# A change to a kernel

A Trainium2 kernel in raw Bass. Each change is traced through the code before it is run; then its result is given, and at the end why.

## The inputs

From the reference program:

~~~python
D_MODEL = 1024
BATCH = 1
SEQ = 512
DEPTH = 1
NORM_EPS = 1e-6
N_MOD = 6
RW_HEADS = 8
RW_HEAD_DIM = 64
RW_WIDTH = RW_HEADS * RW_HEAD_DIM
RW_DECAY_LORA = 64
RW_AAA_LORA = 64
RW_GATE_LORA = 128
RW_GN_EPS = 64e-5
RW_COLS = 3 * RW_WIDTH + RW_DECAY_LORA + RW_AAA_LORA + RW_GATE_LORA
NSA_HEADS = 8
NSA_KV_GROUPS = 2
NSA_HPG = NSA_HEADS // NSA_KV_GROUPS
NSA_HEAD_DIM = 64
NSA_WIDTH = NSA_HEADS * NSA_HEAD_DIM
NSA_KV_WIDTH = NSA_KV_GROUPS * NSA_HEAD_DIM
NSA_N_BRANCH = 3
NSA_COLS = NSA_WIDTH + 6 * NSA_KV_WIDTH + NSA_N_BRANCH * NSA_HEADS
CMP_LEN = 32
CMP_STRIDE = 16
CMP_RATIO = CMP_LEN // CMP_STRIDE
CMP_HIDDEN = 256
SEL_BLK = 64
SEL_RATIO = SEL_BLK // CMP_STRIDE
SEL_TOPN = 16
WINDOW = 512
Q_BLK = 128
ROPE_THETA = 10000.0
MASK_NEG = -1e30
SEL_FORCE = 1e9
N_BRANCHES = 2
MERGE_COLS = N_BRANCHES * D_MODEL
IN_COLS = RW_COLS + NSA_COLS + MERGE_COLS
N_EXPERT_GROUPS = 4
EXPERTS_PER_GROUP = 8
N_EXPERTS = N_EXPERT_GROUPS * EXPERTS_PER_GROUP
~~~

The reference program's inputs, by name, type and shape:

~~~text
x: float32 [1, 512, 1024]
c: float32 [1, 1024]
w_ada: float32 [1, 1024, 6144]
b_ada: float32 [1, 6144]
norm_mix_g: float32 [1, 1024]
w_in: float32 [1, 1024, 5144]
rwkv_mu: float32 [1, 1792]
rwkv_w0: float32 [1, 512]
rwkv_w2: float32 [1, 64, 512]
rwkv_a0: float32 [1, 512]
rwkv_a2: float32 [1, 64, 512]
rwkv_g2: float32 [1, 128, 512]
rwkv_kk: float32 [1, 512]
rwkv_ka: float32 [1, 512]
rwkv_rk: float32 [1, 8, 64]
rwkv_ln_w: float32 [1, 512]
rwkv_ln_b: float32 [1, 512]
cmp_pe_k: float32 [1, 32, 64]
cmp_w1_k: float32 [1, 2048, 256]
cmp_w2_k: float32 [1, 256, 64]
cmp_pe_v: float32 [1, 32, 64]
cmp_w1_v: float32 [1, 2048, 256]
cmp_w2_v: float32 [1, 256, 64]
p_rwkv: float32 [1, 512, 1024]
p_nsa: float32 [1, 512, 1024]
w_out: float32 [1, 1024, 1024]
norm_ffn_g: float32 [1, 1024]
w_router_grp: float32 [1, 1024, 4]
b_router_grp: float32 [1, 4]
w_router_exp: float32 [1, 1024, 32]
b_router_exp: float32 [1, 32]
moe_w_gate: float32 [1, 32, 1024, 512]
moe_w_up: float32 [1, 32, 1024, 512]
moe_w_down: float32 [1, 32, 512, 1024]
norm_final_g: float32 [1024]
~~~

## The kernel

This version passes the check below. Parts that the changes do not touch are left out, as marked.

~~~python
from contextlib import ExitStack
import numpy as np
import concourse.bass as bass
from concourse import mybir
P = 128
D = 1024
T = 512
NT = T // P
KD = D // P
RW = 512
HEADS = 8
HD = 64
CT = RW // P
RW_COLS = 3 * RW + 64 + 64 + 128
ZT_TILES = RW_COLS // P
# ... lines 16 to 19 left out
E = 32
EG = 8
NG = 4
EH = 512
HALF = P // 2
NPAIR = E // 2
OVER = 2 * T // HALF - 1
NBLK = NPAIR + OVER
R = 9
# ... lines 29 to 35 left out
I32 = mybir.dt.int32
# ... lines 37 to 40 left out
def constants():
# ... lines 42 to 59 left out
    half = HD // 2
# ... lines 61 to 68 left out
    seen = np.concatenate([end, [T]])[None, :] <= np.arange(T)[:, None]
# ... lines 70 to 78 left out
    parts["tile_down"] = np.broadcast_to(NT - np.tile(np.arange(NT), 2), (P, 2 * NT))
    parts["entry_down"] = np.broadcast_to(2 * NT - np.arange(2 * NT), (P, 2 * NT))
    late = lambda k: 2 if k == "headspread" else 1 if k.startswith("lvl") else 0
    at, cols, n, common = {}, [], 0, 0
# ... lines 83 to 125 left out
def build(nc, A, out):
# ... lines 127 to 131 left out
    total, arrived, fills, turn_of = [0] * R, [], [0] * R, []
# ... lines 133 to 139 left out
    with ExitStack() as top:
        stage_sems = []
        def sem(name):
            stage_sems.append(nc.alloc_semaphore(name))
            return stage_sems[-1]
# ... lines 145 to 148 left out
        def alloc(ctx, name, shape, dt=F32):
            return ctx.enter_context(nc.sbuf_tensor(name, shape, dt))
# ... lines 151 to 159 left out
        ps = top.enter_context(nc.psum_tensor("ps", [P, 8, 512], F32))
# ... lines 161 to 163 left out
        y_dram = nc.dram_tensor("y_dram", [2 * T, D], F32).ap()
        def C(name):
            a, b = at[name]
            return cst[:, a:b]
        unit_in = [nc.alloc_semaphore(f"unit_in{s}") for s in range(R)]
        unit_free = [nc.alloc_semaphore(f"unit_free{s}") for s in range(R)]
        s_const = sem("s_const")
        s_part = [sem(f"s_part{n}") for n in range(2 * FRONT)]
# ... lines 172 to 175 left out
        def need(eng, name):
            n = index[name]
            eng.wait_ge(unit_in[where[n]], arrived[n])
        def give_back(eng, name):
            eng.sem_inc(unit_free[where[index[name]]], 1)
        def load_units(eng, first, last):
            for n in range(first, last):
                if turn_of[n]:
                    eng.wait_ge(unit_free[where[n]], turn_of[n])
# ... lines 185 to 194 left out
        class Chain:
            def __init__(self, eng, s):
                self.eng, self.s, self.n = eng, s, 0
            def __call__(self, ins):
                self.n += 1
                ins.then_inc(self.s, 1)
                self.eng.wait_ge(self.s, self.n)
        mixers = top.enter_context(ExitStack())
        zrT = alloc(mixers, "zrT", [P, ZT_TILES, T])
# ... lines 204 to 241 left out
        vrep = alloc(stage1, "vrep", [P, 512])
# ... lines 243 to 261 left out
        rT, kT_, vT = zrT[:, 0:4, :], zrT[:, 4:8, :], zrT[:, 8:12, :]
        DK = -float(np.exp(-0.5))
        def chunks(ap):
            return ap.rearrange("p (c t) -> p c t", c=NT)
        s_c, s_h, s_small = sem("s_c"), sem("s_h"), sem("s_small")
        s_csig, s_dve, s_bf, s_par, s_parT = sem("s_csig"), sem("s_dve"), sem("s_bf"), sem("s_par"), sem("s_parT")
        s_acc, s_modp, s_mod, s_zp, s_ze, s_zbz, s_shift = (sem(f"s_{x}") for x in
# ... lines 269 to 274 stand in the diff
            sem(f"w_{n}") for n in "ld th kk sq ss lp e rk use b A rn pool job jobA jobD".split())
        junk1 = ps[:, 6:8, :].rearrange("p b n -> p (b n)")
        s_ak, s_pk, s_csil = sem("s_ak"), sem("s_pk"), sem("s_csil")
        acc1 = early[:, 0:2 * D]
        x_sq, x_ms, x_rt, x_rs, x_sc, x_T, x_ev, s_u1 = (sem(f"x_{n}") for n in "sq ms rt rs sc T ev u1".split())
        xss, xms, xrt, xrs = (n1s[:, n, :] for n in range(4))
        ztiles = [("T", f"zr{t // 4}", t, P * (t % 4)) for t in range(ZT_TILES)]
        ztiles += [("q", "q", i, 0) for i in range(NT)]
        ztiles += [("T", "kcvc", ZT_TILES + t, P * t) for t in range(2)]
# ... lines 284 to 309 left out
        with nc.Block() as block:
# ... lines 311 to 328 left out
            def _(pool):
# ... lines 330 to 335 left out
                row = 0
                for name in ("rwkv_mu", "rwkv_w0", "rwkv_a0", "rwkv_kk", "rwkv_ka"):
                    v = A[name].rearrange("a (t p) -> (a t) p", p=P)
                    pool.dma_start(parr[row:row + v.shape[0], :], v).then_inc(s_par, 16)
# ... lines 340 to 356 left out
                pool.memset(vrep[:, :], 0.0).then_inc(c_v0, 1)
                pool.memset(kcT[:, :], 0.0).then_inc(c_v0, 1)
                pool.memset(zb[:, :, 0:1], 0.0).then_inc(s_zbz, 1)
# ... lines 360 to 365 stand in the diff
                    pool.wait_ge(w_rk, c + 1)
                    link(pool.tensor_tensor(av[:, :], kkn[:, c, :], av[:, :], ALU.mult))
                    pool.wait_ge(w_e, 3 * (c + 1))
                    pool.wait_ge(w_A, c + 1)
                    pool.tensor_tensor(bt[:, c, :], av[:, :], eis[c % 2][:, :], ALU.mult).then_inc(w_b, 1)
                for i in range(NT):
                    pool.wait_ge(s_ze, 21 + i)
                    for b in range(2):
                        k = kv[:, i, 256 * b:256 * b + 128].rearrange("p (h d) -> p h d", d=32)
                        kh = kv[:, i, 256 * b:256 * b + 128].rearrange("p (g c d) -> p g c d", c=2, d=32)
                        t, s_ = (rope_k[:, x_, :].rearrange("p (h d) -> p h d", d=32) for x_ in range(2))
# ... lines 377 to 386 left out
                for n in range(2):
# ... lines 388 to 394 left out
                    pool.sem_inc(c_blk, 1)
                pool.wait_ge(c_ld, 96)
            @block.scalar
            def _(act):
# ... lines 399 to 419 left out
                for n, (kind, _, i, _) in enumerate(ztiles):
# ... lines 421 to 457 left out
                    if n == 13:
                        act.wait_ge(s_shift, 13)
                        act.activation(zrT[0:HD, 12, :], zrT[0:HD, 12, :], ACT.Tanh).then_inc(w_th, 1)
                    if n == 14:
                        act.wait_ge(s_shift, 14)
                        act.activation(zrT[:, 13, :], zrT[:, 13, :], ACT.Sigmoid).then_inc(w_th, 1)
# ... lines 464 to 494 left out
                for n in range(2):
                    act.wait_ge(c_g1, n + 1)
                    act.activation(h2, h1, ACT.Tanh, scale=float(np.sqrt(2 / np.pi))).then_inc(c_th, 1)
            @block.vector
            def _(dve):
# ... lines 500 to 502 left out
                dve.sem_inc(s_csil, 1)
                def ada(u):
# ... lines 505 to 513 left out
                    dve.sem_inc(s_acc, 1)
                for k in range(KD):
# ... lines 516 to 524 left out
                    if k == 1:
# ... lines 526 to 528 left out
                        dve.reciprocal(xrs, xrt).then_inc(x_rs, 1)
                dve.wait_ge(s_ak, KD)
                dve.sem_inc(s_acc, 4)
# ... lines 532 to 539 left out
                dve.sem_inc(s_mod, 4)
# ... lines 541 to 546 left out
                def scan_and_key(c):
# ... lines 548 to 557 left out
                    dve.sem_inc(w_lp, 1)
# ... lines 559 to 577 left out
                def compressed_hidden(k, c):
# ... lines 579 to 585 left out
                    dve.sem_inc(w_jobD, 1)
                    dve.wait_ge(c_th, 2 + c)
                    if c == 0:
                        dve.scalar_tensor_tensor(hidk[:, :, :, :].rearrange("p t g n -> p (t g n)"), h2, 1.0, hx, ALU.add,
                                                 ALU.mult).then_inc(c_h, 1)
# ... lines 591 to 596 stand in the diff
                            dve.tensor_copy(hidv[:, t, :, :, 0:NCMP], h3v[:, t, :, :].unsqueeze(2)
                                            .to_broadcast([P, 2, 4, NCMP])).then_inc(c_h, 1)
                def compressed_out(k, c):
                    if c:
# ... lines 601 to 607 left out
                for n in range(len(ztiles) + 1):
# ... lines 609 to 620 left out
                    if n == 10:
                        dve.wait_ge(w_jobA, by_act[job_at["H", 0]])
                        link(dve.tensor_scalar(norms[:, :], norms[:, :], 1e-12, None, ALU.max))
                        dve.reciprocal(norms[:, :], norms[:, :]).then_inc(w_rn, 1)
                    for k, what, c in jobs_after(n - 1, "SBPKC"):
                        dve.wait_ge(w_job, k + 1)
                        if what == "P":
# ... lines 628 to 630 left out
                            dve.sem_inc(c_pe, 1)
# ... lines 632 to 646 left out
                    if zg0 + 4 <= n < zg0 + 4 + NT:
# ... lines 648 to 651 left out
                        t, s_ = (v.rearrange("p (h d) -> p h d", d=32) for v in (zd[:, 0:512], wtab[:, :]))
# ... lines 653 to 660 left out
            def _(pe):
# ... lines 662 to 684 left out
                def column_sums(s_):
                    pe.wait_ge(s_ak, KD - s_)
# ... lines 687 to 759 left out
                pe.transpose(ps[:, 6, 0:34], parr[:, :], C("ident")[0:34, 0:34]).then_inc(s_parT, 1)
# ... lines 761 to 775 left out
                for n, (kind, name, i, c0) in enumerate(ztiles):
# ... lines 777 to 803 left out
                    if 6 <= n < 6 + CT:
# ... lines 805 to 811 left out
                        if c == CT - 1:
                            pe.wait_ge(w_ss, CT)
                            pe.sem_inc(w_job, 1)
# ... lines 815 to 841 left out
        GI = NI // CT
# ... lines 843 to 845 left out
        with nc.Block() as block:
# ... lines 847 to 865 left out
            def _(dve):
                link = Chain(dve, a_dve)
                dve.tensor_copy(causal_bf[:, :], C("causal")).then_inc(a_bf, 1)
                dve.tensor_copy(ident_bf[:, :], C("ident")).then_inc(a_bf, 1)
# ... lines 870 to 877 left out
                def rows(g):
# ... lines 879 to 953 left out
            def _(pe):
                ident = C("ident")
# ... lines 956 to 996 left out
                def weighted(t):
                    j, i, b = items[t]
                    evicted(t)
                    first, last = t % GI == 0, t % GI == GI - 1
# ... lines 1001 to 1098 left out
        ld, lm, xm, xt, t1 = ([alloc(chunk, f"{n}{q_}", [P, 2, 4, HD]) for q_ in range(2)]
# ... lines 1100 to 1124 left out
        with nc.Block() as block:
# ... lines 1126 to 1163 left out
            def _(dve):
# ... lines 1165 to 1196 left out
                def state_out(c):
                    dve.wait_ge(g_s, c + 1)
                    for p_ in range(2):
                        r0 = HD * p_
                        new = ps[r0:r0 + HD, 6, :].rearrange("p (c n) -> p c n", c=CT)[:, :, r0:r0 + HD]
                        st = state[r0:r0 + HD, :, :]
# ... lines 1203 to 1248 left out
            def _(act):
                def lower(c):
# ... lines 1251 to 1254 left out
                    act.activation(ld[c % 2][r, :, :, :], gb[c % 2][r, :, :, 1, 0:HD], ACT.Copy).then_inc(g_ldA, 1)
# ... lines 1256 to 1300 left out
            def _(pe):
                ident = C("ident")
# ... lines 1303 to 1439 left out
        q_g, q_fin, q_dve, q_pool = (sem(f"q_{n}") for n in "g fin dve pool".split())
        with nc.Block() as block:
# ... lines 1442 to 1465 left out
            def _(pe):
                pe.wait_ge(q_ld, 48)
                for i in range(NT):
                    pe.matmul(ps[:, i, :], zrT[:, 13, P * i:P * i + P], g2[:, :], start=True, stop=True).then_inc(q_g, 1)
        stage3.close()
# ... lines 1471 to 1480 stand in the diff
        fss, frt = (alloc(top, f"f{n}", [P, NT]) for n in ("ss", "rt"))
        uT = alloc(top, "uT2", [P, KD, T])
        more.append(alloc(top, "ring2", [P, R2 - RP, SLOT]))
        mg = alloc(top, "mg", [P, NT, D])
        more += [mod[:, 1:5, :].rearrange("p a n -> p (a n)"), mg[:, :, :].rearrange("p i n -> p (i n)"),
                 uT[:, :, :].rearrange("p k t -> p (k t)")]
        hdT_ = alloc(top, "hdT", [P, EH])
        tmps = zrT[:, 12:14, :]
        wr = alloc(top, "wr", [P, KD, NG + E])
# ... lines 1490 to 1496 left out
        (m_yT, m_yTe, m_p, m_mg, m_mT, m_mTe, m_o, m_h, m_dve, m_h0, m_g, m_wr, m_lg, m_bias, m_wg) = (
            sem(f"m_{n}") for n in "yT yTe p mg mT mTe o h dve h0 g wr lg bias wg".split())
        m_gt = [sem(f"m_gt{n}") for n in range(2)]
        n2s = alloc(top, "n2s", [P, 4, NT])
        xss2, xms2, xrt2, xrs2 = (n2s[:, n, :] for n in range(4))
        n2_sq, n2_ms, n2_rt, n2_rs, n2_u, n2_row, n2_T, n2_ev = (sem(f"n2_{n}") for n in "sq ms rt rs u row T ev".split())
        scratch = uT[:, :, :].rearrange("p k t -> p (k t)")
        used = [0]
        def rb(name, shape, dt=F32):
            n = int(np.prod(shape[1:]))
            words = (n + 1) // 2 if dt == BF16 else n
            v = scratch[0:shape[0], used[0]:used[0] + words]
            used[0] += words
            v = v if dt == F32 else v.bitcast(dt)[:, 0:n]
            axes = "abcd"[:len(shape) - 1]
            return v.rearrange(f"p ({' '.join(axes)}) -> p {' '.join(axes)}", **dict(zip(axes, shape[1:])))
        lg = rb("lg", [P, NT, NG + E])
        gmax, gsum, gpick, m12, e2, den = (rb(n, [P, NT] if n != "m12" else [P, 2, NT]) for n in
# ... lines 1515 to 1520 left out
        oh = rb("oh", [P, 2, NT, E])
        ohb = rb("ohb", [P, NT, E], BF16)
        rank = rb("rank", [P, NT, E])
        cnt, nov, ovi, ovs = (rb(n, [P, E]) for n in ("cnt", "nov", "ovi", "ovs"))
        rx, ex, sx, kx, mx_, bx, px, ox, qx = (rb(n, [P, 2, NT]) for n in "r e s k m b p o q".split())
        at_place = rb("at_place", [P, 2 * NT, P], BF16)
        oh_blk = rb("oh_blk", [P, 2 * NT, NBLK])
        at_block = rb("at_block", [P, 2 * NT, 2, NBLK], BF16)
# ... lines 1529 to 1534 stand in the diff
        kst = rb("kst", [P, 2 * NT, NS])
        ov8 = rb("ov8", [1, 16])
        assert used[0] <= KD * T
        r_a, r_b, r_e, r_oh, r_rk, r_dve, r_at, r_tab, r_sl, r_ov, r_row = (
            sem(f"r_{n}") for n in "a b e oh rk dve at tab sl ov row".split())
        xg = zrT[:, 0:4, :].rearrange("p (b a) n -> p b (a n)", b=2)
        xgT = zrT[:, 4:8, :].rearrange("p (b a) (k t) -> p b (a k) t", b=2, t=P)
        yo = zrT[:, 8:12, :].rearrange("p (b a) n -> p b (a n)", b=2)
        act_g, hd = zrT[:, 12, :], zrT[:, 13, :]
        hdT = hdT_[:, :].rearrange("p (j t) -> p j t", t=P)
        x_in = [sem(f"x_in{q_}") for q_ in range(2)]
# ... lines 1546 to 1557 stand in the diff
                pos = 2 * "gu".index(kind)
            elif kind == "d":
                pos = 4 + 6 * b + (4 if b < NPAIR - 1 else 0)
            else:
                pos = 4 + 6 * (b - 1) + 2 * "gu".index(kind)
            pos += half
            return order[pos % R], pos // R
        def expert_slot(s_, k):
            return ring_slot(s_).rearrange("p (k n) -> p k n", k=k)
        def load_expert(eng, kind, b):
            for half in range(2):
                s_, turns = place_of(kind, b, half)
                if turns == 0 and s_ == 6:
                    eng.wait_ge(n2_u, NT)
# ... lines 1572 to 1578 stand in the diff
                e_ = 2 * b + half
                src = dn[e_] if kind == "d" else gu["gu".index(kind)][e_]
                eng.dma_start(expert_slot(s_, 4 if kind == "d" else KD), src).then_inc(unit_in[s_], 16)
        def need_expert(eng, kind, b):
            out = []
            for half in range(2):
                s_, turns = place_of(kind, b, half)
                eng.wait_ge(unit_in[s_], 16 * turns + (total[s_] + 16))
                out.append(expert_slot(s_, 4 if kind == "d" else KD))
            return out
        def expert_done(eng, kind, b):
            for half in range(2):
                eng.sem_inc(unit_free[place_of(kind, b, half)[0]], 1)
# ... lines 1592 to 1597 stand in the diff
            with eng.If(n_over > 0):
                first()
                with eng.Fori(0, OVER) as v:
                    body(v)
                if last is not None:
                    last()
        ya = [(uT, mg)[j][:, :, :].rearrange("p a b -> p (a b)")[:, D * i:D * i + D] for i in range(NT) for j in range(2)]
        f_in = [sem(f"f_in{n}") for n in range(2 * NT)]
        f_ld, f_eps, f_h, f_sq, f_rt, f_o, f_out, f_dve = (sem(f"f_{n}") for n in "ld eps h sq rt o out dve".split())
        out_t = out[0].rearrange("(i p) d -> i p d", p=P)
        with nc.Block() as block:
            @block.sync
            def _(sp):
# ... lines 1611 to 1617 left out
                sp.dma_start(wr[:, :, 0:NG], A["w_router_grp"][0].rearrange("(p k) n -> p k n", k=KD)).then_inc(m_wr, 16)
                sp.dma_start(wr[:, :, NG:], A["w_router_exp"][0].rearrange("(p k) n -> p k n", k=KD)).then_inc(m_wr, 16)
# ... lines 1620 to 1624 left out
                    sp.wait_ge(m_mg, 2 * (i - 1))
                    gate(i)
                for kind, b in (("g", 0), ("u", 0), ("g", 1), ("u", 1), ("d", 0)):
                    load_expert(sp, kind, b)
# ... lines 1629 to 1635 stand in the diff
                    e_ = sp.value_load(over[0:1, bass.ds(v, 1)], min_val=0, max_val=E - 1)
                    for m in range(2):
                        sp.dma_start(expert_slot(m, KD), gu[m][e_]).then_inc(v_ld, 16)
# ... lines 1639 to 1652 stand in the diff
                for i in range(NT):
                    sp.wait_ge(f_o, i + 1)
                    sp.dma_start(out_t[i], ya[2 * i]).then_inc(f_out, 16)
                sp.wait_ge(f_out, 16 * NT)
            @block.gpsimd
            def _(pool):
# ... lines 1659 to 1662 left out
                pool.memset(xg, 0.0).then_inc(x_clear, 1)
# ... lines 1664 to 1668 left out
                def gather(b):
                    q_ = b % 2
                    wait(pool, e_xT, b - 1)
                    pool.indirect_dma_start(xg[:, q_, :], None, u2_dram,
                                            bass.IndirectOffsetOnAxis(ap=slots[:, b:b + 1], axis=0),
                                            bounds_check=T - 1, oob_is_err=False)\
                        .then_inc(x_in[q_], 16)
                def store(b):
                    pool.wait_ge(e_y, 2 * b + 2)
                    pool.indirect_dma_start(y_dram, bass.IndirectOffsetOnAxis(ap=y_at[:, b:b + 1], axis=0), yo[:, b % 2, :],
                                            None, bounds_check=2 * T - 1, oob_is_err=False)\
                        .then_inc(y_st[b % 2], 16)
                pool.wait_ge(r_sl, 1)
                pool.wait_ge(x_clear, 1)
                gather(0)
                gather(1)
                pool.wait_ge(r_ya, 1)
# ... lines 1686 to 1711 stand in the diff
            def _(act):
                for n in range(NT):
                    act.wait_ge(m_yT, n + 1)
                    act.activation(yrT[:, :, P * n:P * n + P], ps[:, n, :].rearrange("p (j t) -> p j t", j=4), ACT.Copy)\
# ... lines 1716 to 1738 left out
                act.activation(e2[:, :], e2[:, :], ACT.Exp).then_inc(r_e, 1)
# ... lines 1740 to 1744 left out
                def finish(b):
                    act.wait_ge(e_hT, b + 1)
                    wait(act, e_d, 2 * b)
                    act.activation(hdT, ps[:, 6, :].rearrange("p (j t) -> p j t", j=4), ACT.Copy).then_inc(e_he, 1)
# ... lines 1749 to 1753 left out
                def first():
                    act.wait_ge(e_hd, NPAIR)
                def body(v):
                    act.wait_ge(v_g, v + 1)
                    act.activation(act_g, ps[:, 0, :], ACT.Silu).then_inc(v_sl, 1)
# ... lines 1759 to 1761 left out
                for i in range(NT):
                    act.wait_ge(f_h, i + 1)
# ... lines 1764 to 1770 left out
            def _(dve):
                link = Chain(dve, m_dve)
                for n in range(8):
                    i, j = n // 2, n % 2
                    cols = slice(512 * j, 512 * j + 512)
# ... lines 1776 to 1781 left out
                    dve.tensor_tensor(mg[:, i, cols], tmps[:, 0, :], tmps[:, 1, :], ALU.add).then_inc(m_mg, 1)
                dve.wait_ge(m_mg, 8)
                dve.sem_inc(unit_free[R2 - 1], 1)
# ... lines 1785 to 1788 left out
                for i in range(NT):
                    for j in range(2):
                        cols = slice(512 * j, 512 * j + 512)
                        dve.wait_ge(m_o, n + 1)
                        link(dve.tensor_tensor(tmps[:, 0, :], ps[:, 4 + n % 3, :], mod[:, 2, cols], ALU.mult))
                        dve.tensor_tensor(h[:, i, cols], h[:, i, cols], tmps[:, 0, :], ALU.add).then_inc(m_h, 1)
# ... lines 1795 to 1799 left out
                    dve.reciprocal(xrs2[:, i:i + 1], xrt2[:, i:i + 1]).then_inc(n2_rs, 1)
# ... lines 1801 to 1815 left out
                TT, TS = dve.tensor_tensor, dve.tensor_scalar
# ... lines 1817 to 1828 left out
                TT(ge[:, :, :], lgg, wide(gmax[:, :], NG), ALU.subtract).then_inc(r_a, 1)
# ... lines 1830 to 1844 left out
                TT(ohb[:, :, :], oh[:, 0, :, :], oh[:, 1, :, :], ALU.add).then_inc(r_oh, 1)
                R_, E_, S_, K_, M_, B_, X_, O_, Q_ = (v[:, :, :] for v in (rx, ex, sx, kx, mx_, bx, px, ox, qx))
                TT(e2[:, :], m12[:, 1, :], m12[:, 0, :], ALU.subtract).then_inc(r_b, 1)
# ... lines 1848 to 1876 left out
                TT(at_place[:, :, :], C("iota").unsqueeze(1).to_broadcast([P, 2 * NT, P]),
                   xq.unsqueeze(2).to_broadcast([P, 2 * NT, P]), ALU.is_equal).then_inc(r_at, 1)
                link(TT(oh_blk[:, :, :], C("iota")[:, 0:NBLK].unsqueeze(1).to_broadcast([P, 2 * NT, NBLK]),
                        bq.unsqueeze(2).to_broadcast([P, 2 * NT, NBLK]), ALU.is_equal))
                TS(at_block[:, :, 0, :], oh_blk[:, :, :], C("place"), None, ALU.mult).then_inc(r_at, 1)
                TT(at_block[:, :, 1, :], oh_blk[:, :, :], C("tile_down").unsqueeze(2).to_broadcast([P, 2 * NT, NBLK]),
                   ALU.mult).then_inc(r_at, 1)
                TT(at_entry[:, :, :], oh_blk[:, :, :], C("entry_down").unsqueeze(2).to_broadcast([P, 2 * NT, NBLK]),
                   ALU.mult).then_inc(r_row, 1)
# ... lines 1886 to 1891 stand in the diff
                dve.wait_ge(r_e, 2)
# ... lines 1893 to 1906 stand in the diff
                        .then_inc(e_xe, 1)
                def gated(b):
                    dve.wait_ge(e_u, b + 1)
                    expert_done(dve, "u", b)
# ... lines 1911 to 1918 stand in the diff
                        else:
# ... lines 1920 to 1926 stand in the diff
                    gated(b)
# ... lines 1928 to 1937 stand in the diff
                    dve.wait_ge(v_sl, v + 1)
# ... lines 1939 to 1965 stand in the diff
            def _(pe):
                ident = C("ident")
                for n in range(NT):
                    src = yr(n)
                    for j in range(4):
                        ins = pe.transpose(ps[:, n, P * j:P * j + P], src[:, j, :], ident)
# ... lines 1972 to 2000 left out
                pe.sem_inc(unit_free[0], 1)
# ... lines 2002 to 2069 left out
                ins.then_inc(r_ent, 1)
# ... lines 2071 to 2090 left out
                def hidden(b):
                    pe.wait_ge(e_hd, b + 1)
                    wait(pe, e_he, b)
                    src = hd.rearrange("t (p j) -> t j p", j=4)
                    for j in range(4):
                        ins = pe.transpose(ps[:, 6, P * j:P * j + P], src[:, j, :], ident)
                    ins.then_inc(e_hT, 1)
                def down(b):
                    w = need_expert(pe, "d", b)
# ... lines 2100 to 2111 stand in the diff
                for b in range(1, NPAIR):
                    product("g", b)
                    hidden(b - 1)
                    product("u", b)
                    if b + 1 < NPAIR:
                        tokens(b + 1)
                    down(b - 1)
                hidden(NPAIR - 1)
                down(NPAIR - 1)
                def first():
                    pe.wait_ge(e_y, 2 * NPAIR)
                    pe.wait_ge(e_xe, NPAIR)
                def body(v):
                    pe.wait_ge(v_x, 16 * v + 16)
# ... lines 2126 to 2128 left out
                    ins.then_inc(v_xT, 1)
                    pe.wait_ge(v_xe, v + 1)
                    pe.wait_ge(v_ld, 48 * v + 48)
# ... lines 2132 to 2135 left out
                    ins.then_inc(v_g, 1)
                    pe.wait_ge(v_hd, v + 1)
                    src = hd.rearrange("t (p j) -> t j p", j=4)
                    for j in range(4):
                        ins = pe.transpose(ps[:, 6, P * j:P * j + P], src[:, j, :], ident)
                    ins.then_inc(v_hT, 1)
                    pe.wait_ge(v_he, v + 1)
                    for c in range(2):
                        for j in range(4):
# ... lines 2145 to 2151 stand in the diff
        'b_router_grp', 'w_router_exp', 'b_router_exp', 'moe_w_gate', 'moe_w_up', 'moe_w_down', 'norm_final_g']
def kernel(**inputs):
    import numpy as _np
    import concourse.bacc as _bacc
# ... lines 2156 to 2170 left out
~~~

## The check

Each version is built for the chip and then run in the instruction-level simulator with its race detector on. The run must end, and the outputs must be finite and agree with the reference within bounds. A version can fail by a data race, a semaphore race, a deadlock, NaN or inf, wrong values, a read of memory that it has not written, or a refusal by the build. The simulator fills memory that was never written with NaN and refuses most reads of bytes that still belong to an earlier tile.

## Change 1, to the kernel above

~~~diff
--- before.py
+++ after.py
@@ -269,6 +269,7 @@
             "acc modp mod zp ze zbz shift".split())
         c_ld, c_pe, c_kc, c_blk, c_g1, c_th, c_h, c_kT, c_dve, c_v0 = (
             sem(f"c_{n}") for n in "ld pe kc blk g1 th h kT dve v0".split())
+        c_fill = sem("c_fill")
         s_gd = [sem(f"s_gd{n}") for n in range(2)]
         (w_ld, w_th, w_kk, w_sq, w_ss, w_lp, w_e, w_rk, w_use, w_b, w_A, w_rn, w_pool, w_job,
          w_jobA, w_jobD) = (
@@ -360,6 +361,9 @@
                 pool.wait_ge(s_small, 48)
                 pool.wait_ge(s_par, 96)
                 pool.wait_ge(w_ld, 64)
+                pool.wait_ge(c_v0, 2)
+                pool.dma_start(y_dram.rearrange("(p b) (a d) -> p (b a) d", p=P, a=2),
+                               vrep[:, :].unsqueeze(1).to_broadcast([P, 4 * T // P, 512])).then_inc(c_fill, 16)
                 for c in range(CT):
                     pool.wait_ge(w_jobD, by_dve[job_at["S", c]])
                     pool.wait_ge(w_jobA, by_act[job_at["A", c]])
@@ -591,6 +595,7 @@
                         dve.wait_ge(c_h, 1)
                     else:
                         dve.wait_ge(c_v0, 2)
+                        dve.wait_ge(c_fill, 16)
                         link(dve.scalar_tensor_tensor(h3, h2, 1.0, hx, ALU.add, ALU.mult))
                         h3v = h3.rearrange("p (t g n) -> p t g n", t=2, g=2)
                         for t in range(2):
@@ -1471,10 +1476,13 @@
         rwkv.close()
         end_stage()
         h = alloc(top, "h", [P, NT, D])
-        wts = alloc(top, "wts", [P, NT, 2])
+        wts = alloc(top, "wts", [P, 2, NT])
+        tok_at, w_at = (alloc(top, n, [P, NBLK]) for n in ("tok_at", "w_at"))
+        ovw = alloc(top, "ovw", [P, 2])
+        toks = alloc(top, "toks", [P, NT])
         slots = alloc(top, "slots", [P, NBLK], I32)
         over = alloc(top, "over", [1, 16], I32)
-        idx = alloc(top, "idx", [P, 2], I32)
+        idx = alloc(top, "idx", [P, 1], I32)
         y_at = alloc(top, "y_at", [P, NBLK], I32)
         gf = mod[:, 0, :]
         eps = alloc(top, "eps", [P, 1])
@@ -1529,6 +1537,8 @@
         at_entry = rb("at_entry", [P, 2 * NT, NBLK], BF16)
         hi = rb("hi", [P, NBLK])
         hi2 = rb("hi2", [P, NBLK])
+        w_blk = rb("w_blk", [P, 2 * NT, NBLK])
+        w_part = rb("w_part", [P, 3, 2 * NT, NBLK], BF16)
         in0 = rb("in0", [1, OVER, E])
         NS = T // HALF - 1
         nst = rb("nst", [P, E, NS])
@@ -1546,12 +1556,15 @@
         y_st = [sem(f"y_st{q_}") for q_ in range(2)]
         e_xT, e_xe, e_g, e_sl, e_u, e_hd, e_hT, e_he, e_d, e_y = (
             sem(f"e_{n}") for n in "xT xe g sl u hd hT he d y".split())
-        v_ld, v_idx, v_row, v_x, v_xT, v_xe, v_g, v_sl, v_hd, v_hT, v_he, v_d, v_y, v_st, v_seen = (
-            sem(f"v_{n}") for n in "ld idx row x xT xe g sl hd hT he d y st seen".split())
+        v_ld, v_idx, v_x, v_xT, v_xe, v_g, v_sl, v_hd, v_hT, v_he, v_d, v_y, v_seen = (
+            sem(f"v_{n}") for n in "ld idx x xT xe g sl hd hT he d y seen".split())
         gu = [A[f"moe_w_{n}"][0].rearrange("e (p k) n -> e p k n", k=KD) for n in ("gate", "up")]
         dn = A["moe_w_down"][0].rearrange("e (p j) n -> e p j n", j=4)
         order = (1, 2, 0, 5, 3, 4, 6, 7, 8)
-        x_clear, r_ya, r_ent = sem("x_clear"), sem("r_ya"), sem("r_ent")
+        x_clear, r_ya, r_ent, r_wp, r_wt = (sem(n) for n in ("x_clear", "r_ya", "r_ent", "r_wp", "r_wt"))
+        e_mat, e_diag, e_wat, e_dve, f_c = (sem(n) for n in ("e_mat", "e_diag", "e_wat", "e_dve", "f_c"))
+        d_rest = [sem(f"d_rest{n}") for n in range(2)]
+        v_tok, v_wt, v_m1, v_m2, v_m, v_cm, v_c = (sem(f"v_{n}") for n in "tok wt m1 m2 m cm c".split())
         y_rows = y_dram.rearrange("(j i p) d -> i j p d", j=2, p=P)
         def place_of(kind, b, half):
             if b == 0 and kind != "d":
@@ -1572,7 +1585,7 @@
                 elif turns == 0 and s_ == 7:
                     eng.wait_ge(n2_row, 16 * NT)
                 elif turns == 0 and s_ == 8:
-                    eng.wait_ge(r_ent, 1)
+                    eng.wait_ge(r_wt, 1)
                     eng.wait_ge(r_ov, 1)
                 else:
                     eng.wait_ge(unit_free[s_], turns + fills[s_])
@@ -1592,6 +1605,14 @@
         def wait(eng, s_, v):
             if v > 0:
                 eng.wait_ge(s_, v)
+        def matrix(b):
+            return zrT[:, 2 + b % 2, :].rearrange("p (i t) -> p i t", i=NT)
+        diag = wr[:, :, :].rearrange("p k n -> p (k n)")[:, 0:2 * P].rearrange("p (j t) -> p j t", j=2)
+        yo_over = zrT[:, 6:8, :].rearrange("p a n -> p (a n)")
+        mat_over = zrT[:, 0, :].rearrange("p (i t) -> p i t", i=NT)
+        bank_of = (0, 4, 6, 2)
+        def two_banks(i):
+            return ps[:, bank_of[i]:bank_of[i] + 2, :].rearrange("p b n -> p (b n)")
         def further(eng, first, body, last=None):
             eng.wait_ge(r_ov, 1)
             n_over = eng.value_load(over[0:1, OVER:16], min_val=0, max_val=OVER)
@@ -1629,7 +1650,21 @@
                 for b in range(2, NPAIR):
                     for kind in "gud":
                         load_expert(sp, kind, b - (kind == "d"))
-                load_expert(sp, "d", NPAIR - 1)
+                for c in range(2):
+                    for half in range(2):
+                        s_, turns = place_of("d", NPAIR - 1, half)
+                        if c == 0:
+                            sp.wait_ge(unit_free[s_], turns + fills[s_])
+                        sp.dma_start(expert_slot(s_, 4)[:, :, 512 * c:512 * c + 512],
+                                     dn[2 * NPAIR - 2 + half][:, :, 512 * c:512 * c + 512])\
+                            .then_inc((unit_in[s_], d_rest[half])[c], 16)
+                for q_ in range(2):
+                    sp.wait_ge(y_st[q_], 16 * (NPAIR // 2 - 1))
+                    s_, turns = place_of("g", NPAIR - 1, q_)
+                    sp.wait_ge(unit_free[s_], turns + 1 + fills[s_])
+                for i in range(NT):
+                    for j in range(2):
+                        sp.dma_start(ya[2 * i + j], y_rows[i, j]).then_inc(f_in[2 * i + j], 16)
                 def first():
                     sp.wait_ge(e_d, 2 * NPAIR)
                 def body(v):
@@ -1639,14 +1674,7 @@
                     sp.dma_start(expert_slot(2, 4), dn[e_]).then_inc(v_ld, 16)
                     sp.wait_ge(v_d, v + 1)
                     sp.sem_inc(v_seen, 1)
-                def last():
-                    sp.wait_ge(v_st, 16 * OVER)
-                for q_ in range(2):
-                    sp.wait_ge(y_st[q_], 16 * (NPAIR // 2))
-                further(sp, first, body, last)
-                for i in range(NT):
-                    for j in range(2):
-                        sp.dma_start(ya[2 * i + j], y_rows[i, j]).then_inc(f_in[2 * i + j], 16)
+                further(sp, first, body)
                 sp.wait_ge(m_wr, 80)
                 sp.wait_ge(m_h0, 16)
                 sp.wait_ge(f_ld, 16)
@@ -1686,26 +1714,23 @@
                 for b in range(NPAIR):
                     if b + 2 < NPAIR:
                         gather(b + 2)
-                    store(b)
+                    if b < NPAIR - 2:
+                        store(b)
                 for q_ in range(2):
-                    pool.wait_ge(y_st[q_], 16 * (NPAIR // 2))
+                    pool.wait_ge(y_st[q_], 16 * (NPAIR // 2 - 1))
                 def first():
                     pool.wait_ge(e_xT, NPAIR)
+                    pool.wait_ge(e_wat, 1)
                 def body(v):
                     pool.tensor_copy(idx[:, 0:1], slots[:, bass.ds(v + NPAIR, 1)]).then_inc(v_idx, 1)
-                    pool.tensor_copy(idx[:, 1:2], y_at[:, bass.ds(v + NPAIR, 1)]).then_inc(v_row, 1)
+                    pool.tensor_copy(ovw[:, 0:1], tok_at[:, bass.ds(v + NPAIR, 1)]).then_inc(v_tok, 1)
+                    pool.tensor_copy(ovw[:, 1:2], w_at[:, bass.ds(v + NPAIR, 1)]).then_inc(v_wt, 1)
                     pool.wait_ge(v_idx, v + 1)
-                    pool.sem_inc(v_seen, 1)
-                    pool.wait_ge(v_row, v + 1)
                     pool.sem_inc(v_seen, 1)
                     pool.indirect_dma_start(xg[:, 0, :], None, u2_dram,
                                             bass.IndirectOffsetOnAxis(ap=idx[:, 0:1], axis=0),
                                             bounds_check=T - 1, oob_is_err=False).then_inc(v_x, 16)
-                    pool.wait_ge(v_y, 2 * v + 2)
-                    pool.sem_inc(v_seen, 1)
-                    pool.indirect_dma_start(y_dram, bass.IndirectOffsetOnAxis(ap=idx[:, 1:2], axis=0), yo[:, 0, :],
-                                            None, bounds_check=2 * T - 1, oob_is_err=False).then_inc(v_st, 16)
-                    pool.wait_ge(v_st, 16 * v + 16)
+                    pool.wait_ge(v_c, NT * v + NT)
                     pool.sem_inc(v_seen, 1)
                 further(pool, first, body)
             @block.scalar
@@ -1886,6 +1911,7 @@
                 dve.wait_ge(r_tab, 1)
                 link(TS(hi[:, :], ps[:, 2, NBLK:2 * NBLK], -float(P), float(T), ALU.mult, ALU.add))
                 dve.tensor_tensor(slots[:, :], hi[:, :], ps[:, 2, 0:NBLK], ALU.add).then_inc(r_sl, 1)
+                link(dve.scalar_tensor_tensor(tok_at[:, :], hi[:, :], -float(T), ps[:, 2, 0:NBLK], ALU.add, ALU.add))
                 dve.wait_ge(r_ent, 1)
                 link(TS(hi2[:, :], ps[:, 3, 0:NBLK], -float(P), 2.0 * T, ALU.mult, ALU.add))
                 dve.tensor_tensor(y_at[:, :], hi2[:, :], ps[:, 2, 0:NBLK], ALU.add).then_inc(r_ya, 1)
@@ -1893,14 +1919,20 @@
                 link(dve.tensor_reduce(gsum[:, :], ge[:, :, :], AX, ALU.add))
                 link(TS(den[:, :], e2[:, :], 1.0, None, ALU.add))
                 link(TT(den[:, :], den[:, :], gsum[:, :], ALU.mult))
-                link(dve.reciprocal(wts[:, :, 0], den[:, :]))
-                link(TT(wts[:, :, 1], wts[:, :, 0], e2[:, :], ALU.mult))
+                link(dve.reciprocal(wts[:, 0, :], den[:, :]))
+                link(TT(wts[:, 1, :], wts[:, 0, :], e2[:, :], ALU.mult))
                 link(TT(in0[:, :, :], ovi[0:1, :].unsqueeze(1).to_broadcast([1, OVER, E]),
                         C("iota")[0:1, 0:OVER].unsqueeze(2).to_broadcast([1, OVER, E]), ALU.is_le))
                 link(dve.tensor_reduce(ov8[:, 0:OVER], in0[:, :, :], AX, ALU.add))
                 link(TS(ov8[:, 0:OVER], ov8[:, 0:OVER], E - 1.0, None, ALU.min))
                 link(dve.tensor_copy(ov8[:, OVER:16], ovi[0:1, E - 1:E]))
                 dve.tensor_copy(over[:, :], ov8[:, :]).then_inc(r_ov, 1)
+                link(TT(w_blk[:, :, :], oh_blk[:, :, :], wts[:, :, :].rearrange("p j i -> p (j i)").unsqueeze(2)
+                        .to_broadcast([P, 2 * NT, NBLK]), ALU.mult))
+                for m in range(2):
+                    link(dve.tensor_copy(w_part[:, m, :, :], w_blk[:, :, :]))
+                    link(TT(w_blk[:, :, :], w_blk[:, :, :], w_part[:, m, :, :], ALU.subtract))
+                dve.tensor_copy(w_part[:, 2, :, :], w_blk[:, :, :]).then_inc(r_wp, 1)
                 def tokens(b):
                     dve.wait_ge(e_xT, b + 1)
                     dve.tensor_copy(xgT[:, b % 2, :, :], ps[:, 4:6, :].rearrange("p b (k t) -> p (b k) t", k=4))\
@@ -1911,8 +1943,8 @@
                     dve.wait_ge(e_sl, b + 1)
                     wait(dve, e_hT, b)
                     dve.tensor_tensor(hd, act_g, ps[:, 1, :], ALU.mult).then_inc(e_hd, 1)
-                def finish(b):
-                    for c in range(2):
+                def finish(b, *one):
+                    for c in one or range(2):
                         dve.wait_ge(e_d, 2 * b + c + 1)
                         if c == 0:
                             wait(dve, y_st[b % 2], 16 * (b // 2))
@@ -1920,7 +1952,17 @@
                             expert_done(dve, "d", b)
                         dve.tensor_tensor(yo[:, b % 2, 512 * c:512 * c + 512], ps[:, 2 + c, :],
                                           mod[:, 5, 512 * c:512 * c + 512], ALU.mult).then_inc(e_y, 1)
+                e_link = Chain(dve, e_dve)
+                def places(b):
+                    e_link(dve.scalar_tensor_tensor(toks[:, :], C("tile_down")[:, 0:NT], float(P),
+                                                    tok_at[:, b:b + 1].to_broadcast([P, NT]), ALU.mult, ALU.add))
+                    e_link(TT(matrix(b), C("iota").unsqueeze(1).to_broadcast([P, NT, P]),
+                              toks[:, :].unsqueeze(2).to_broadcast([P, NT, P]), ALU.is_equal))
+                    e_link(TS(matrix(b), matrix(b), w_at[:, b:b + 1], None, ALU.mult))
+                    dve.sem_inc(e_mat, 1)
                 tokens(0)
+                dve.wait_ge(r_wt, 1)
+                dve.tensor_copy(w_at[:, :], ps[:, 3, 2 * NBLK:3 * NBLK]).then_inc(e_wat, 1)
                 gated(0)
                 tokens(1)
                 for b in range(1, NPAIR):
@@ -1928,10 +1970,26 @@
                     if b + 1 < NPAIR:
                         tokens(b + 1)
                     finish(b - 1)
-                finish(NPAIR - 1)
+                    if b == NPAIR - 2:
+                        dve.wait_ge(e_wat, 1)
+                        places(NPAIR - 2)
+                        places(NPAIR - 1)
+                        for j in range(2):
+                            dve.tensor_scalar(diag[:, j, :], C("ident"), wts[:, j, NT - 1:NT], None, ALU.mult)\
+                                .then_inc(e_diag, 1)
+                f_link = Chain(dve, f_dve)
+                def summed(i):
+                    for j in range(2):
+                        dve.wait_ge(f_in[2 * i + j], 16)
+                        f_link(dve.scalar_tensor_tensor(h[:, i, :], ya[2 * i + j], wts[:, j, i:i + 1], h[:, i, :], ALU.mult,
+                                                        ALU.add))
+                finish(NPAIR - 1, 0)
+                summed(0)
+                finish(NPAIR - 1, 1)
+                for i in range(1, NT - 1):
+                    summed(i)
                 def first():
-                    for q_ in range(2):
-                        dve.wait_ge(y_st[q_], 16 * (NPAIR // 2))
+                    pass
                 def body(v):
                     dve.wait_ge(v_xT, v + 1)
                     dve.tensor_copy(xgT[:, 0, :, :], ps[:, 4:6, :].rearrange("p b (k t) -> p (b k) t", k=4)).then_inc(v_xe, 1)
@@ -1939,27 +1997,38 @@
                     dve.tensor_tensor(hd, act_g, ps[:, 1, :], ALU.mult).then_inc(v_hd, 1)
                     dve.wait_ge(v_hT, v + 1)
                     dve.tensor_copy(hdT, ps[:, 6, :].rearrange("p (j t) -> p j t", j=4)).then_inc(v_he, 1)
+                    dve.wait_ge(v_tok, v + 1)
+                    dve.scalar_tensor_tensor(toks[:, :], C("tile_down")[:, 0:NT], float(P),
+                                             ovw[:, 0:1].to_broadcast([P, NT]), ALU.mult, ALU.add).then_inc(v_m1, 1)
+                    dve.wait_ge(v_m1, v + 1)
+                    TT(mat_over, C("iota").unsqueeze(1).to_broadcast([P, NT, P]),
+                       toks[:, :].unsqueeze(2).to_broadcast([P, NT, P]), ALU.is_equal).then_inc(v_m2, 1)
+                    dve.wait_ge(v_m2, v + 1)
+                    dve.sem_inc(v_seen, 1)
+                    dve.wait_ge(v_wt, v + 1)
+                    TS(mat_over, mat_over, ovw[:, 1:2], None, ALU.mult).then_inc(v_m, 1)
                     dve.wait_ge(v_d, v + 1)
                     for c in range(2):
-                        dve.tensor_tensor(yo[:, 0, 512 * c:512 * c + 512], ps[:, 2 + c, :],
+                        dve.tensor_tensor(yo_over[:, 512 * c:512 * c + 512], ps[:, 2 + c, :],
                                           mod[:, 5, 512 * c:512 * c + 512], ALU.mult).then_inc(v_y, 1)
-                further(dve, first, body)
-                link = Chain(dve, f_dve)
+                    for i in range(NT):
+                        dve.wait_ge(v_cm, NT * v + i + 1)
+                        dve.tensor_tensor(h[:, i, :], h[:, i, :], two_banks(i), ALU.add).then_inc(v_c, 1)
+                def last():
+                    dve.wait_ge(v_c, NT * OVER)
+                further(dve, first, body, last)
                 dve.wait_ge(f_ld, 16)
-                def summed(i):
-                    dve.wait_ge(f_in[2 * i], 16)
-                    link(dve.scalar_tensor_tensor(h[:, i, :], ya[2 * i], wts[:, i, 0:1], h[:, i, :], ALU.mult, ALU.add))
-                    dve.wait_ge(f_in[2 * i + 1], 16)
-                    dve.scalar_tensor_tensor(h[:, i, :], ya[2 * i + 1], wts[:, i, 1:2], h[:, i, :], ALU.mult, ALU.add)\
-                        .then_inc(f_h, 1)
+                def whole(i):
+                    dve.wait_ge(f_c, i + 1)
+                    dve.tensor_tensor(h[:, i, :], h[:, i, :], two_banks(i), ALU.add).then_inc(f_h, 1)
                 def normed(i):
                     dve.wait_ge(f_rt, i + 1)
-                    link(dve.reciprocal(frt[:, i:i + 1], frt[:, i:i + 1]))
+                    f_link(dve.reciprocal(frt[:, i:i + 1], frt[:, i:i + 1]))
                     dve.scalar_tensor_tensor(ya[2 * i], h[:, i, :], frt[:, i:i + 1], gf, ALU.mult, ALU.mult)\
                         .then_inc(f_o, 1)
-                summed(0)
+                whole(0)
                 for i in range(1, NT):
-                    summed(i)
+                    whole(i)
                     normed(i - 1)
                 normed(NT - 1)
             @block.tensor
@@ -2100,12 +2169,21 @@
                     pe.wait_ge(e_he, b + 1)
                     wait(pe, e_y, 2 * b)
                     for c in range(2):
+                        if b == NPAIR - 1 and c:
+                            for half in range(2):
+                                pe.wait_ge(d_rest[half], 16)
                         for j in range(4):
                             for r in range(2):
                                 ins = pe.matmul(ps[HALF * r:HALF * r + HALF, 2 + c, :], hdT[:, j, HALF * r:HALF * r + HALF],
                                                 w[r][:, j, 512 * c:512 * c + 512], start=(j == 0), stop=(j == 3))
                         ins.then_inc(e_d, 1)
                 tokens(0)
+                pe.wait_ge(r_wp, 1)
+                for m in range(3):
+                    for n in range(2 * NT):
+                        ins = pe.matmul(ps[:, 3, 2 * NBLK:3 * NBLK], at_place[:, n, :], w_part[:, m, n, :],
+                                        start=(m + n == 0), stop=(m == 2 and n == 2 * NT - 1))
+                ins.then_inc(r_wt, 1)
                 product("g", 0)
                 product("u", 0)
                 tokens(1)
@@ -2145,7 +2223,30 @@
                             ins = pe.matmul(ps[:, 2 + c, :], hdT[:, j, :], expert_slot(2, 4)[:, j, 512 * c:512 * c + 512],
                                             start=(j == 0), stop=(j == 3))
                     ins.then_inc(v_d, 1)
-                further(pe, first, body)
+                    pe.wait_ge(v_y, 2 * v + 2)
+                    pe.wait_ge(v_m, v + 1)
+                    for i in range(NT):
+                        for c in range(2):
+                            ins = pe.matmul(ps[:, bank_of[i] + c, :], mat_over[:, i, :], yo_over[:, 512 * c:512 * c + 512],
+                                            start=True, stop=True)
+                        ins.then_inc(v_cm, 1)
+                def last():
+                    pe.wait_ge(v_c, NT * OVER)
+                further(pe, first, body, last)
+                pe.wait_ge(e_y, 2 * NPAIR)
+                pe.wait_ge(e_mat, 2)
+                for i in range(NT):
+                    if i == NT - 1:
+                        pe.wait_ge(e_diag, 2)
+                        for j in range(2):
+                            pe.wait_ge(f_in[2 * i + j], 16)
+                    for c in range(2):
+                        cols = slice(512 * c, 512 * c + 512)
+                        terms = [(diag[:, j, :], ya[2 * i + j][:, cols]) for j in range(2)] if i == NT - 1 else []
+                        terms += [(matrix(b)[:, i, :], yo[:, b % 2, cols]) for b in (NPAIR - 2, NPAIR - 1)]
+                        for m, (one, rows) in enumerate(terms):
+                            ins = pe.matmul(ps[:, bank_of[i] + c, :], one, rows, start=(m == 0), stop=(m == len(terms) - 1))
+                    ins.then_inc(f_c, 1)
 _INS = ['x', 'c', 'w_ada', 'b_ada', 'norm_mix_g', 'w_in', 'rwkv_mu', 'rwkv_w0', 'rwkv_w2', 'rwkv_a0', 'rwkv_a2',
         'rwkv_g2', 'rwkv_kk', 'rwkv_ka', 'rwkv_rk', 'rwkv_ln_w', 'rwkv_ln_b', 'cmp_pe_k', 'cmp_w1_k', 'cmp_w2_k',
         'cmp_pe_v', 'cmp_w1_v', 'cmp_w2_v', 'p_rwkv', 'p_nsa', 'w_out', 'norm_ffn_g', 'w_router_grp',
~~~

### Trace

**Step 1. The hunks in order.**
- Stage 1: semaphore `c_fill`; Pool fills `y_dram` from zeroed `vrep`; DVE waits `c_fill` before `h3`/`hidv`.
- `wts` becomes [P,2,NT]; `tok_at`, `w_at`, `ovw` and `toks` are new; `idx` is narrower.
- Scratch gains `w_blk` and `w_part`. Semaphores change. Slot 8's first load waits `r_wt` instead of `r_ent`.
- New views: `matrix(b)` on zrT tiles 2 and 3, `diag` on `wr`, `yo_over` on tiles 6-7, `mat_over` on tile 0, `two_banks`.
- SP: the last down load is split in columns, and `ya` loads move before the overflow loop.
- Pool: stores only for b<14; the overflow scatter goes.
- DVE: `tok_at`, weight parts, `places`, early `summed`, overflow combine, `whole`.
- PE: weight matmuls into bank 3, combine matmuls in the loop and at the end.

**Step 2. Fill of y_dram.** 1024 rows split as p=128, b=8, a=2 give 16 runs of 512, and `4 * T // P` is 16, so the shapes agree. The source `vrep` [P,512] is zeroed by one of two memsets counted on `c_v0`, and Pool waits for 2. Could `hidv` overwrite `vrep` while the DMA reads it? `dve.wait_ge(c_fill, 16)` stands before the h3 and hidv writes, and 16 is the full count of the only DMA on it. Later stores come in a later block, after that wait.

**Step 3. Scratch space.** The region is KD*T = 4096 words. Printed pieces: lg 144, small ones 28, oh 256, ohb 64, rank 128, four of E 128, nine of 8 = 72, at_place 512, oh_blk 248, at_block 248, at_entry 124, hi and hi2 62, w_blk 248, w_part 372, in0 480, nst 224, kst 56, ov8 16. The sum is 3410. Lines 1515 to 1520 are left out, so 686 words remain for them and the total cannot be closed. The new resident tiles are under 300 bytes.

**Step 4. Lifetime of the scratch under slot 8.** d0 half 0 is position 8, order[8]=8, turn 0. It waits `r_wt` and `r_ov`. `r_wt` follows the PE reads of `at_place` and `w_part`; PE's earlier `at_entry` matmuls complete before it. DVE's scratch work ends with `r_wp`, which PE waits for. Can this cycle? PE runs tokens(0), then waits `r_wp`; DVE increments `r_wp` before its own tokens(0). SP is blocked only at d0, after g0, u0, g1 and u1. There is no cycle.

**Step 5. Token arithmetic.** hi = T - 128*(NT-i), so tok_at = token - T, and 0 for an empty slot. toks = 128*(NT-i') + token - 512 = token - 128i'. In the right tile this is 0..127, in another it is outside. An empty slot gives 128..512, never equal to an iota value. The matrix is [slot, token], the right lhsT for yo [slot, column].

**Step 6. Weights.** `w_blk` multiplies oh_blk by wts in (j i) order, the order that `tile_down` repeats. Three bf16 parts recover the fp32 value. The 24 matmuls write bank 3 columns 62 to 92, with start on the first only. The Trainium skill's PSUM page says that start clears bits, not data, over the bank; the entry result there was already read for `hi2`, in DVE order before `r_wp`. `w_at` is copied out before gated(0), and down(0) needs that through e_hd and e_he.

**Step 7. Does matrix(14/15) overwrite live xg?** Tiles 2 and 3 are xg buffer 1, last gathered for block 15. At b=14 DVE has passed tokens(15), which waits e_xT 16, so PE has read it. The overflow gathers only to buffer 0. `diag` uses 256 of wr's 288 words, long after the router product.

**Step 8. Early loads of ya.** They write uT and mg, slots 8 and 7. g15 has positions 88 and 89: order[7]=7, order[8]=8, turn 9. The wait is 10+fills, all ten frees of each. u15 is 90,91 (slots 1,2), d14 is 92,93 (0,5), d15 is 94,95 (3,4): none touches 7 or 8 again. Seven stores per parity give y_st 112 = 16*(8-1), which SP and finish(14), finish(15) use. Entries of blocks 14 and 15 and of the overflow stay zero from the fill.

**Step 9. Split load.** c=0 raises unit_in by 16, which need_expert awaits; c=1 raises `d_rest[half]`, which PE awaits before column half 1. Both DMAs follow the unit_free wait on SP. Each half has its own semaphore, so neither can fill the other's count.

**Step 10. Could summed(0) block finish(15,1)?** It needs f_in[0] and f_in[1], hence stores through 13 and g15 released; DVE has already produced e_y 28. SP's d15 load needs slots 3 and 4 free, last used by u14 and d13, both done. It proceeds.

**Step 11. Overflow loop, v=0, a middle trip, v=14.** Pool's gather v waits v_c 4v, by the end of trip v-1. DVE writes mat_over after v_xT, so tile 0 has been read. yo_over lies in xgT buffer 1, unused here, while yo keeps blocks 14 and 15. Combine banks are 0-1 (read before v_hd), 4-5 (v_xe), 6-7 (v_he) and 2-3 (v_y 2v+2, awaited). Trip v+1's transposes need the gather that needed v_c 4v+4, so every bank is drained. `ovw` is rewritten only after v_c. At v=14, PE and DVE await v_c 60. Rows skipped by the bounds check keep finite data, and their weight is 0.

**Step 12. Final combine.** PE awaits e_y 32 and e_mat 2; banks 0-7 were read by then. i=3 adds diag times ya[6], ya[7] after both f_in; h[3] was not summed, so nothing counts twice. `whole(i)` has one PSUM input. ya[6] is rewritten only in normed(3), after f_c 4. SP's overflow loads use slots 0 to 2 after e_d 32. The output of ACT's square (lines 1764 to 1770) is left out; a PSUM or yo target there would matter, but none is printed.

**Step 13. Weighing.** No printed line yields a fault. The riskiest new access is the early ya write into slots 7 and 8, closed by `sp.wait_ge(unit_free[s_], turns + 1 + fills[s_])`; next is the vrep fill, closed by the `c_fill` wait. What remains uncertain is the scratch total and ACT's unseen scratch. The forecast is a pass.

Verdict before the run: it passes the check (chance of passing: 77 in 100).

### Result

The version passed the check. It also gave the right result on a Trainium2 chip.

## Why change 1 passed

A near version failed with a semaphore race:

~~~text
SemaphoreRace: PE (I-8362) waits for semaphore $103 unit_in3 >= 192, which can be met by SP (I-5673) (incremented it to 192) and also by SP (I-5676) (incremented it to 208): on hardware the wait may pass after either.
~~~

From that version to this one:

~~~diff
--- before.py
+++ after.py
@@ -1564,4 +1564,5 @@
         x_clear, r_ya, r_ent, r_wp, r_wt = (sem(n) for n in ("x_clear", "r_ya", "r_ent", "r_wp", "r_wt"))
         e_mat, e_diag, e_wat, e_dve, f_c = (sem(n) for n in ("e_mat", "e_diag", "e_wat", "e_dve", "f_c"))
+        d_rest = [sem(f"d_rest{n}") for n in range(2)]
         v_tok, v_wt, v_m1, v_m2, v_m, v_cm, v_c = (sem(f"v_{n}") for n in "tok wt m1 m2 m cm c".split())
         y_rows = y_dram.rearrange("(j i p) d -> i j p d", j=2, p=P)
@@ -1656,5 +1657,6 @@
                             sp.wait_ge(unit_free[s_], turns + fills[s_])
                         sp.dma_start(expert_slot(s_, 4)[:, :, 512 * c:512 * c + 512],
-                                     dn[2 * NPAIR - 2 + half][:, :, 512 * c:512 * c + 512]).then_inc(unit_in[s_], 16)
+                                     dn[2 * NPAIR - 2 + half][:, :, 512 * c:512 * c + 512])\
+                            .then_inc((unit_in[s_], d_rest[half])[c], 16)
                 for q_ in range(2):
                     sp.wait_ge(y_st[q_], 16 * (NPAIR // 2 - 1))
@@ -2170,6 +2172,5 @@
                         if b == NPAIR - 1 and c:
                             for half in range(2):
-                                s_, turns = place_of("d", b, half)
-                                pe.wait_ge(unit_in[s_], 16 * turns + (total[s_] + 32))
+                                pe.wait_ge(d_rest[half], 16)
                         for j in range(4):
                             for r in range(2):
~~~

The easiest place to break is the last down load, b = 15. Each half is now loaded by two DMAs, one per 512 columns, with no wait between the `c` passes. PE must start on columns 0 to 511 when the first DMA has landed.

In the near version both DMAs incremented `unit_in[s_]`. For half 0, `place_of` gives position 94, slot 3, turn 10. PE's first wait is `16 * turns + (total[s_] + 16)`; the message's 192 makes `total[3]` 16. The first DMA takes `unit_in3` to 192 and the second to 208. The message says the wait for 192 can be met by either SP increment.

This version sends the second DMA's count elsewhere: `.then_inc((unit_in[s_], d_rest[half])[c], 16)`. PE waits `pe.wait_ge(d_rest[half], 16)` before column half 1. Each semaphore then has one DMA in flight, so a full count means that DMA's data.

The deciding rule comes from the message. The Trainium skill's DMA page supports it: with two DMAs in flight on one semaphore, the later one's early engine completions can fill the count before the earlier has landed. The near version on a chip: not run.

The trace in hindsight. Step 9 decided it: each column half has its own semaphore, "so neither can fill the other's count". That is what the near version lacked. Recounted: position 94 gives slot 3 and 95 slot 4, turn 10; g15 sits at 88 and 89, slots 7 and 8, turn 9; seven stores per parity give 112; the scratch pieces in step 3 sum to 3410, leaving 686; the overflow ends at `v_c` 60. Step 13 ranked the early `ya` write and the `vrep` fill as riskiest and left out the split load. Steps 3 and 12 rested on left-out lines; the result settles that the scratch fits and that ACT's unseen output does no harm.

To carry over. When one load is split into two DMAs that are in flight together and the consumer waits for the first part separately, check that each part increments its own semaphore, since a count on a shared one does not say which DMA has landed.
